# A change to a kernel

A Trainium2 kernel in Tile for eight cores. Each change is traced through the code before it is run; then its result is given, and at the end why.

## The inputs

From the reference program:

~~~python
D_MODEL = 1024
BATCH = 1
SEQ = 1024
DEPTH = 1
FOURIER_GROUPS = 4
FOURIER_GROUP_DIM = 128
D_FOURIER = FOURIER_GROUPS * FOURIER_GROUP_DIM
D_CONV = D_MODEL
CONV_WIDTH = 3
N_BRANCHES = 2
D_IN_PROJ = D_FOURIER + 3 * D_CONV + N_BRANCHES * D_MODEL
N_EXPERTS = 16
EC_CAPACITY = 2
D_EXPERT = 2048
N_MOD = 6
RMS_EPS = 1e-6
kernel_name = "hybrid_fourier_shortconv_ecmoe_block"
_drawn_inputs = setup_float32
def setup_float32(seed: int = 0) -> dict:
    key = jax.random.key(0)
    ks = jax.random.split(key, 20)
    f32 = jnp.float32
    nrm = lambda k, shape, scale: (jax.random.normal(k, shape, f32) * scale).astype(f32)
    D = D_MODEL
    return {
        "x": nrm(ks[0], (BATCH, SEQ, D), 1.0),
        "c": nrm(ks[1], (BATCH, D), 1.0),
        "w_ada": nrm(ks[2], (DEPTH, D, N_MOD * D), 0.5 * D ** -0.5),
        "b_ada": nrm(ks[3], (DEPTH, N_MOD * D), 0.02),
        "g_norm_mix": 1.0 + nrm(ks[4], (DEPTH, D), 0.02),
        "w_in": nrm(ks[5], (DEPTH, D, D_IN_PROJ), D ** -0.5),
        "b_gate": nrm(ks[6], (DEPTH, N_BRANCHES * D), 0.02),
        "w_fourier": nrm(ks[7], (DEPTH, D_FOURIER, D), D_FOURIER ** -0.5),
        "w_conv": nrm(ks[8], (DEPTH, CONV_WIDTH, D_CONV), CONV_WIDTH ** -0.5),
        "w_conv_out": nrm(ks[9], (DEPTH, D_CONV, D), D_CONV ** -0.5),
        "w_o": nrm(ks[10], (DEPTH, D, D), D ** -0.5),
        "g_norm_moe": 1.0 + nrm(ks[11], (DEPTH, D), 0.02),
        "w_router": nrm(ks[12], (DEPTH, D, N_EXPERTS), D ** -0.5),
        "b_router": nrm(ks[13], (DEPTH, N_EXPERTS), 0.01),
        "w_gate_e": nrm(ks[14], (DEPTH, N_EXPERTS, D, D_EXPERT), D ** -0.5),
        "w_up_e": nrm(ks[15], (DEPTH, N_EXPERTS, D, D_EXPERT), D ** -0.5),
        "w_down_e": nrm(ks[16], (DEPTH, N_EXPERTS, D_EXPERT, D), D_EXPERT ** -0.5),
        "g_final": 1.0 + nrm(ks[17], (D,), 0.02),
    }
def setup_float32(seed=0):
    import zlib
    import numpy as np
    out = dict(_drawn_inputs(seed))
    spreads = {}
    factors = {'b_ada': 2.846,
     'g_norm_mix': 7.05,
     'b_gate': 8.0,
     'g_norm_moe': 53.294,
     'b_router': 64.0,
     'g_final': 8.56,
     'w_fourier': 3.914}
    for name, (base, spread) in spreads.items():
        noise = np.random.default_rng([zlib.crc32(name.encode()), seed]).standard_normal(out[name].shape)
        drawn = base * np.exp(spread * noise) if base else spread * noise
        out[name] = __import__('jax').numpy.asarray(drawn.astype(out[name].dtype))
    for name, factor in factors.items():
        out[name] = (out[name] * factor).astype(out[name].dtype)
    return out
def setup_inputs():
    return {k: jnp.asarray(v).astype(jnp.bfloat16) for k, v in setup_float32(0).items()}
~~~

## The kernel

This version passes the check below.

~~~python
import contextlib
import numpy as np
import ml_dtypes
import concourse.bass as bass
from concourse import mybir
from concourse.libnrt import PhysicalAddress
from concourse.replica_groups import get_dma_mask_from_physical, logical_to_physical_core_id
BF = mybir.dt.bfloat16
F16 = mybir.dt.float16
F32 = mybir.dt.float32
I32 = mybir.dt.int32
ALU = mybir.AluOpType
ACT = mybir.ActivationFunctionType
AX = mybir.AxisListType
G8 = [list(range(8))]
CORES = ("core_a", "core_b", "hbm")
OFF = {
    "wada": 0, "wfo": 0, "rfi": 8, "aT": 0, "P": 8,
    "xT": 12, "xh": 14, "junk": 16, "wco": 12, "yeB0": 12, "yeB1": 16, "yeB2": 20, "yeB3": 24, "yeB4": 26,
    "win": 28, "dft": 40, "h2a0": 28, "h2a1": 36, "yeA0": 28, "yeA1": 36, "y": 44,
    "wrow": 43, "hA": 48, "hB": 56, "ev0": 48, "ev1": 55, "fin": 64,
    "wo": 64,
    "sga": 80, "sgb": 82, "scv": 84, "sf": 86, "jk0": 80, "jk1": 82, "PT": 80, "pall": 84,
    "csb": 87, "cv": 91, "tcv": 96, "hf": 16, "ft": 24, "turn0": 43, "turn1": 45.25, "uu": 100, "u2": 102, "fcs": 103, "fcr": 105,
    "gm": 91, "zT": 87, "xr": 87, "h2": 89, "x1T": 93,
    "t1": 96, "t2": 100, "Pw": 100, "sil0": 87, "sil1": 89, "xe": 91,
    "xm": 107,
}
def input_shard_spec():
    return {
        "w_ada": (None, None, CORES),
        "b_ada": (None, CORES),
        "w_gate_e": (None, CORES, None, None),
        "w_up_e": (None, CORES, None, None),
        "w_down_e": (None, CORES, None, None),
    }
def _tables():
    bf = ml_dtypes.bfloat16
    s = np.arange(128, dtype=np.float64)[:, None]
    k = np.arange(260, dtype=np.float64)[None, :]
    dft = np.zeros((2, 128, 2, 260), np.float64)
    turn = np.zeros((2, 8))
    for half in range(2):
        th = 2 * np.pi * s * (2 * k + half) / 1024.0
        dft[half, :, 0] = np.cos(th) / 32
        dft[half, :, 1] = -np.sin(th) / 32
        ph = np.pi * (2 * np.arange(4) + half) / 4.0
        turn[half] = np.concatenate([np.cos(ph), np.sin(ph)])
    d = np.arange(128, dtype=np.float64)
    ph = 2 * np.pi * np.outer(d, d) / 128.0
    cst = np.zeros((128, 2, 128), np.float64)
    cst[:, 0] = np.cos(ph) / np.sqrt(128.0)
    cst[:, 1] = np.sin(ph) / np.sqrt(128.0)
    f = np.zeros((128, 27), np.float32)
    f[:, 18] = d
    f = np.stack([f] * 8)
    sel = np.zeros((8, 48, 2, 128), np.float64)
    for c in range(8):
        for e in range(2):
            for j in range(3):
                sel[c, 16 * j + 2 * c + e, e, :] = 1.0
        f[c, :, c % 2] = 1.0
        f[c, :, 19:27] = turn[c % 2]
        f[c, :, 16] = 1.0 if c % 2 == 0 else -1.0
        f[c, :, 17] = np.full(128, 7 - c, np.int32).view(np.float32)
    cst = cst.astype(bf)
    return (dft.astype(np.float16), cst, f, sel.astype(bf))
def kernel(tc, ins, outs):
    with tc.manual_schedule():
        _body(tc, ins, outs)
def _body(tc, ins, outs):
    nc = tc.nc
    pe, dve, act, pool_e, sp = nc.tensor, nc.vector, nc.scalar, nc.gpsimd, nc.sync
    out = outs[0]
    t_dft, t_cst, t_f, t_sel = _tables()
    d_dft = nc.inline_tensor(t_dft, name="k_dft")
    d_cst = nc.inline_tensor(t_cst, name="k_cst")
    d_f = nc.inline_tensor(t_f, name="k_f")
    d_sel = nc.inline_tensor(t_sel, name="k_sel")
    x = ins["x"][0]
    sync_dep = mybir.DependencyInfo(mybir.DependencyClass.Sync, mybir.DependencyReason.DATA)
    def after(inst, gate):
        tc.add_manual_dep(inst.ins, gate.ins.name, sync_dep, reason="pace")
    with contextlib.ExitStack() as es:
        keep = es.enter_context(tc.sbuf_pool(name="keep", bufs=1))
        pmm = es.enter_context(tc.psum_pool(name="pmm", bufs=1))
        psum = es.enter_context(tc.psum_pool(name="psum", bufs=1))
        rpool = es.enter_context(tc.sbuf_pool(name="rpool", bufs=1))
        wpool = es.enter_context(tc.sbuf_pool(name="wpool", bufs=1))
        def R(name, shape, dt):
            kb = OFF[name] if name in OFF else OFF[name.rstrip("0123456789")]
            return rpool.tile(shape, dt, name=name, offset=int(kb * 1024))
        def K(name, shape, dt):
            return keep.tile(shape, dt, name=name)
        n_mm = [0]
        def ps_mm(name):
            n_mm[0] += 1
            return pmm.tile([128, 512], F32, name=name, offset=(n_mm[0] % 4) * 2048)
        def ps_tp(name, dt=F16):
            return psum.tile([128, 8, 128], dt, name=name, tag="tp", bufs=2)
        def ps_sm(name):
            return psum.tile([128, 512], F32, name=name, tag="sm", bufs=2)
        ccol = K("ccol", [128, 8], BF)
        wada = R("wada", [128, 8, 768], BF)
        wa = ins["w_ada"][0].rearrange("(p k) n -> p k n", p=128)
        act.dma_start(out=ccol[:], in_=ins["c"][0, :].rearrange("(p k) -> p k", p=128))
        sp.dma_start(out=wada[:, 0:2, :], in_=wa[:, 0:2, :])
        pid = nc.partition_id()
        cst = K("cst", [128, 6, 128], BF)
        cst2 = K("cst2", [128, 3, 128], BF)
        ident, cosd, sind, tie0, iota = (cst[:, i, :] for i in range(5))
        tie1 = cst[:, 5, :].bitcast(F16)
        ones, id_16th, id_x16 = (cst2[:, i, :] for i in range(3))
        dve.memset(ones, 1.0)
        pool_e.affine_select(out=ident, in_=ones, pattern=[[1, 128]], compare_op=ALU.is_equal, fill=0.0, base=0, channel_multiplier=-1)
        pool_e.iota(iota, pattern=[[1, 128]], base=0, channel_multiplier=0, allow_small_or_imprecise_dtypes=True)
        wz = K("wz", [128, 512], BF)
        dve.memset(wz[:], 0.0)
        def warm(n, tag="tp"):
            ps = psum.tile([128, 512], F32, name="warm", tag=tag, bufs=2)
            for _ in range(n):
                pe.matmul(ps[:], wz[:, 0:128], wz[:], start=True, stop=True)
        marks = K("marks", [1, 8], F32)
        n_mark = [0]
        def mark():
            n_mark[0] += 1
            return pool_e.memset(marks[:, n_mark[0] - 1:n_mark[0]], 0.0)
        cf = K("cf", [128, 27], F32)
        sel = K("sel", [48, 2, 128], BF)
        sgn = cf[:, 16:17]
        blk = cf[:, 17:18].bitcast(I32)
        id16 = K("id16", [128, 128], F16)
        modc = K("modc", [128, 8, 6], F32)
        colr = K("colr", [128, 6], F32)
        rg = K("rg", [128, 8, 2, 128], F16)
        slr = K("slr", [128, 8, 2], F32)
        rc = K("rc", [128, 8, 128], F16)
        rf = K("rf", [128, 8, 64], BF)
        a2 = K("a2", [128, 1024], F16)
        b2 = K("b2", [128, 1024], F16)
        gf = K("gf", [128, 1024], F16)
        gfin = K("gfin", [128, 1024], BF)
        xhi = K("xhi", [128, 1024], F16)
        small = K("small", [128, 16], F32)
        mhalf = K("mhalf", [128, 1], F32)
        grow = K("grow", [8, 128], BF)
        vrow = K("vrow", [13, 128], BF)
        bada = K("bada", [6, 128], BF)
        gfrow = K("gfrow", [1, 1024], BF)
        wr = K("wr", [128, 8, 16], BF)
        br = K("br", [1, 16], BF)
        win = R("win", [128, 8, 768], BF)
        dft = R("dft", [128, 2, 2, 260], F16)
        xm = R("xm", [128, 1024], BF)
        wi = ins["w_in"][0].rearrange("(k p) n -> p k n", p=128)
        offs = {0: 512 + 2048, 1: 512, 2: None, 5: 512 + 1024}
        def load_win(j, ks=slice(0, 8)):
            o = offs[j]
            src = wi[:, :, bass.ds(pid * 128 + o, 128)] if o is not None else wi[:, :, bass.ds((pid // 2) * 128, 128)]
            return sp.dma_start(out=win[:, ks, j * 128:(j + 1) * 128], in_=src[:, ks, :])
        sp.dma_start(out=xm[:], in_=x[bass.ds(pid * 128, 128), :])
        for i in range(1, 4):
            sp.dma_start(out=wada[:, 2 * i:2 * i + 2, :], in_=wa[:, 2 * i:2 * i + 2, :])
        wrow = R("wrow", [8, 2048], BF)
        act.dma_start(out=wrow[:], in_=ins["w_router"][0].rearrange("(k p) e -> k (p e)", p=128))
        act.dma_start(out=cst[:, 1:3, :], in_=d_cst[:, :, :])
        act.dma_start(out=bada[:], in_=ins["b_ada"][0, :].rearrange("(j p) -> j p", j=6))
        load_win(0, slice(0, 7))
        pool_e.memset(mhalf[:], -0.5)
        pool_e.dma_start(out=cf[:], in_=d_f[bass.ds(pid, 1), :, :].rearrange("o p c -> p (o c)"))
        pool_e.dma_start(out=grow[:], in_=ins["g_norm_mix"][0, :].rearrange("(k p) -> k p", k=8))
        NW = 7
        order = []
        for e in range(2):
            for i in range(4):
                order += [(e, "g", i), (e, "u", i)]
            order += [(e, "d", i) for i in range(4)]
        place = ["W"] * 7 + [48, 56, 12, 20, 64, 72] + ["W"] * 7 + [64, 72] + ["W"] * 2
        chunks = {}
        loads = []
        def load_half(gate=None, quarter=None):
            j, h = divmod(len(loads), 2)
            e, kind, i = order[j]
            if h == 0 and quarter != 1:
                if place[j] == "W":
                    w = wpool.tile([128, 4096], BF, name=f"w{kind}{e}{i}", tag="w", bufs=NW)
                else:
                    w = rpool.tile([128, 4096], BF, name=f"w{kind}{e}{i}", offset=place[j] * 1024)
                chunks[e, kind, i] = w
            w = chunks[e, kind, i]
            dst = w[:].rearrange("p (k n) -> p k n", k=8)
            if kind == "d" and e and i >= 2:
                dst = w[:].rearrange("p (k n) -> p k n", k=16)[:, 8 * h:8 * h + 8, :]
                src = ins["w_down_e"][0, e, h * 1024:(h + 1) * 1024, 256 * i:256 * i + 256]
            elif kind == "d":
                n, kk = divmod(i, 2)
                dst = dst[:, 4 * h:4 * h + 4, :]
                src = ins["w_down_e"][0, e, kk * 1024 + h * 512:kk * 1024 + (h + 1) * 512, n * 512:(n + 1) * 512]
            else:
                dst = dst[:, :, h * 256:(h + 1) * 256]
                src = ins["w_gate_e" if kind == "g" else "w_up_e"][0, e, :, i * 512 + h * 256:i * 512 + (h + 1) * 256]
            src = src.rearrange("(k p) n -> p k n", p=128)
            if quarter is not None:
                dst, src = (a[:, 4 * quarter:4 * quarter + 4, :] for a in (dst, src))
            d = sp.dma_start(out=dst, in_=src)
            if gate is not None:
                after(d, gate)
            if len(loads) >= 4:
                after(d, loads[-4])
            if quarter != 0:
                loads.append(d)
        def load_chunk(gate=None):
            load_half(gate)
            load_half()
        hA = R("hA", [128, 8, 512], F16)
        hB = R("hB", [128, 8, 512], F16)
        hh = (hA, hB)
        cc_cm = tc.collective(replica_groups=G8, shared_outs=[modc[:], hA[:], hB[:], rg[:], rc[:], rf[:]], sems=9)
        cc = cc_cm.__enter__()
        sc = K("sc", [128, 8], F32)
        cT = K("cT", [128, 8], F16)
        ss = K("ss", [128, 4], F32)
        junk = R("junk", [128, 1024], BF)
        xh = R("xh", [128, 1024], F16)
        xT = R("xT", [128, 8, 128], F16)
        act.activation(sc[:], ccol[:], ACT.Sigmoid)
        dve.tensor_tensor(cT[:], sc[:], ccol[:], ALU.mult)
        act.activation(junk[:, 0:576], xm[:, 0:576], ACT.Square, accum_out=ss[:, 0:1])
        dve.scalar_tensor_tensor(junk[:, 576:1024], xm[:, 576:1024], 1.0, xm[:, 576:1024], ALU.mult, ALU.mult, accum_out=ss[:, 1:2])
        dve.tensor_copy(id16[:], ident)
        dve.tensor_tensor(ss[:, 2:3], ss[:, 0:1], ss[:, 1:2], ALU.add)
        dve.tensor_scalar(ss[:, 2:3], ss[:, 2:3], 1.0 / 1024, 1e-6, ALU.mult, ALU.add)
        pool_e.tensor_tensor(ss[:, 3:4], ss[:, 2:3], mhalf[:], ALU.pow)
        dve.tensor_scalar(xh[:], xm[:], ss[:, 3:4], None, ALU.mult)
        pr = ps_sm("pr")
        ptb = ps_sm("ptb")
        pbv = ptb[:].bitcast(BF)
        def matvec(ks):
            for k in ks:
                for j in range(6):
                    pe.matmul(pr[:, j:j + 1], wada[:, k, j * 128:(j + 1) * 128], cT[:, k:k + 1], start=(k == 0 and j == 0), stop=(k == 7 and j == 5))
        warm(9)
        pe.transpose(pbv[:, 0:6], bada[:], ident[0:6, 0:6])
        badaT = K("badaT", [128, 6], F32)
        dve.tensor_copy(badaT[:], pbv[:, 0:6])
        matvec((0, 1))
        warm(3)
        pt = ps_tp("pt_x")
        for k in range(8):
            pe.transpose(pt[:, k, :], xh[:, k * 128:(k + 1) * 128], id16[:])
        act.copy(xT[:, 0:4, :], pt[:, 0:4, :])
        dve.tensor_copy(xT[:, 4:8, :], pt[:, 4:8, :])
        def send_x(dst, k0, sem):
            inc = cc.remote_dma_broadcast_einops(dst, xT[:, k0:k0 + dst.shape[2] // 128, :].rearrange("p k t -> p (k t)"), remote_sem=sem, repeat="R p f -> S p R f")
            cc.wait_inc(sem, inc, acquire=[dst])
        send_x(hA[:, :, 0:256], 0, cc.sems[1])
        matvec((2, 3))
        warm(1)
        matvec((4, 5))
        warm(3)
        matvec((6, 7))
        dve.tensor_tensor(colr[:], pr[:, 0:6], badaT[:], ALU.add)
        inc = cc.remote_dma_broadcast_einops(modc[:], colr[:], remote_sem=cc.sems[0], repeat="R p f -> S p R f")
        cc.wait_inc(cc.sems[0], inc, acquire=[modc[:]])
        send_x(hA[:, :, 256:512], 2, cc.sems[7])
        send_x(hB[:, :, 0:256], 4, cc.sems[2])
        send_x(hB[:, :, 256:512], 6, cc.sems[8])
        mk = mark()
        after(load_win(0, slice(7, 8)), mk)
        load_win(1)
        sp.dma_start(out=vrow[8:11, :], in_=ins["w_conv"][0, :, bass.ds(pid * 128, 128)])
        sp.dma_start(out=vrow[0:8, :], in_=ins["g_norm_moe"][0, :].rearrange("(k p) -> k p", k=8))
        for h in range(2):
            sp.dma_start(out=vrow[11 + h:12 + h, :], in_=ins["b_gate"][0:1, bass.ds(pid * 256 + 128 * h, 128)])
        load_win(2)
        paced = []
        def load_paced(dst, src):
            d = sp.dma_start(out=dst, in_=src)
            if len(paced) >= 2:
                after(d, paced[-2])
            paced.append(d)
        sp.dma_start(out=dft[:, :, 0, :], in_=d_dft[bass.ds(pid % 2, 1), :, :, :].rearrange("o p c k -> p (o c) k"))
        load_win(5)
        paced.append(sp.dma_start(out=win[:, :, 384:640], in_=wi[:, :, bass.ds(pid * 256 + 3584, 256)]))
        wo = R("wo", [128, 8, 1024], BF)
        wfo = R("wfo", [128, 4, 1024], BF)
        for i in range(2):
            load_paced(wo[:, 4 * i:4 * i + 4, :], ins["w_o"][0, 512 * i:512 * (i + 1), :].rearrange("(k p) n -> p k n", p=128))
        sp.dma_start(out=br[:], in_=ins["b_router"][0:1, :])
        sp.dma_start(out=sel[:], in_=d_sel[bass.ds(pid, 1)].rearrange("o k e c -> k (o e) c"))
        sp.dma_start(out=gfrow[:], in_=ins["g_final"][:].rearrange("(o n) -> o n", o=1))
        ptg = ps_tp("pt_g", BF)
        pe.transpose(ptg[:, 0, 0:8], grow[:], ident[0:8, 0:8])
        gT = K("gT", [128, 8], F32)
        vT = K("vT", [128, 13], F32)
        wcol = K("wcol", [128, 3], F32)
        dve.tensor_copy(gT[:], ptg[:, 0, 0:8])
        for e in range(16):
            pe.transpose(ptg[:, 2, 8 * e:8 * e + 8], wrow[:].rearrange("k (p e) -> k p e", e=16)[:, :, e], ident[0:8, 0:8])
        warm(4)
        row = cf[:, 18:19]
        id512 = K("id512", [128, 128], BF)
        dve.tensor_scalar(id_16th, ident, 1.0 / 16, None, ALU.mult)
        dve.tensor_scalar(id_x16, ident, 16.0, None, ALU.mult)
        modf = modc[:].rearrange("p r j -> p (r j)")
        am = K("am", [128, 8], F32)
        dve.scalar_tensor_tensor(am[:], modf[:, 8:16], 1.0, gT[:], ALU.add, ALU.mult)
        def hv(k, lo=0, hi=8):
            return hh[k // 4][:, lo:hi, (k % 4) * 128:(k % 4 + 1) * 128]
        hf = R("hf", [128, 8, 4, 128], F16)
        for k in range(8):
            if k in (1, 5):
                act.activation(hv(k), hv(k), ACT.Identity, bias=modf[:, k:k + 1], scale=am[:, k:k + 1])
            else:
                dve.tensor_scalar(hv(k), hv(k), am[:, k:k + 1], modf[:, k:k + 1], ALU.mult, ALU.add)
        mod16 = K("mod16", [128, 56], F16)
        a2c = K("a2c", [128, 8], F32)
        r56 = K("r56", [56, 128], F16)
        ft = R("ft", [128, 512], F16)
        def fold(k):
            if k == 3:
                pool_e.tensor_scalar(ft[:].rearrange("p (t c) -> p t c", t=4), hv(k, 4, 8), sgn, None, ALU.mult)
                pool_e.tensor_tensor(hf[:, k, :, :], ft[:].rearrange("p (t c) -> p t c", t=4), hv(k, 0, 4), ALU.add)
            else:
                dve.scalar_tensor_tensor(hf[:, k, :, :], hv(k, 4, 8), sgn, hv(k, 0, 4), ALU.mult, ALU.add)
        def tok4(ap):
            return ap.rearrange("p (t c) -> p t c", t=4)
        def chan_part(j, ps, ks):
            for k in ks:
                for n in range(2):
                    pe.matmul(tok4(ps[n][:]), win[:, k, j * 128:(j + 1) * 128], hv(k, 4 * n, 4 * n + 4), start=(k == 0), stop=(k == 7))
        kA, kB = (0, 1, 2, 3), (4, 5, 6, 7)
        def chan(j, name):
            ps = [ps_mm(f"{name}{n}") for n in range(2)]
            chan_part(j, ps, kA + kB)
            return ps
        pc = [ps_mm(f"pc{n}") for n in range(2)]
        pv = [ps_mm(f"pv{n}") for n in range(2)]
        chan_part(0, pc, kA)
        chan_part(0, pc, kB[:2])
        warm(1)
        chan_part(0, pc, kB[2:])
        pe.transpose(ptg[:, 1, 0:13], vrow[:], ident[0:13, 0:13])
        chan_part(1, pv, kA + kB)
        for k in (0, 3, 1, 2):
            fold(k)
        dve.tensor_copy(vT[:], ptg[:, 1, 0:13])
        act.copy(wr[:], ptg[:, 2, :].rearrange("p (e k) -> p k e", k=8))
        dve.tensor_scalar(wcol[:], vT[:, 8:11], 2.0**-6, None, ALU.mult)
        dve.tensor_copy(mod16[:, 0:48], modf)
        dve.scalar_tensor_tensor(a2c[:], modf[:, 32:40], 1.0, vT[:, 0:8], ALU.add, ALU.mult)
        dve.tensor_copy(mod16[:, 48:56], a2c[:])
        for k in range(4, 8):
            fold(k)
        turned = [R(f"turn{i}", [128, 2, 260], F32) for i in range(2)]
        for i in range(2):
            for c in range(2):
                pool_e.tensor_tensor(turned[i][:, c, :].rearrange("p (j q) -> p j q", q=4), dft[:, c, 0, :].rearrange("p (j q) -> p j q", q=4), cf[:, 19 + 4 * i:23 + 4 * i].unsqueeze(1).to_broadcast([128, 65, 4]), ALU.mult)
        pool_e.tensor_tensor(dft[:, 0, 1, :], turned[0][:, 0, :], turned[1][:, 1, :], ALU.add)
        pool_e.tensor_tensor(dft[:, 1, 1, :], turned[0][:, 1, :], turned[1][:, 0, :], ALU.subtract)
        csb = R("csb", [128, 1024], F32)
        for n in range(2):
            act.copy(csb[:, n * 512:(n + 1) * 512], pc[n][:])
        cv = R("cv", [128, 1026], F32)
        dve.memset(cv[:, 0:1], 0.0)
        dve.memset(cv[:, 1025:1026], 0.0)
        for n in range(2):
            dve.tensor_tensor(cv[:, 1 + n * 512:513 + n * 512], pv[n][:], csb[:, n * 512:(n + 1) * 512], ALU.mult)
        tcv = R("tcv", [128, 1024], F32)
        def conv_step(i):
            if i == 0:
                dve.tensor_scalar(tcv[:], cv[:, 0:1024], wcol[:, 0:1], None, ALU.mult)
            else:
                dve.scalar_tensor_tensor(tcv[:], cv[:, i:1024 + i], wcol[:, i:i + 1], tcv[:], ALU.mult, ALU.add)
        uu = R("uu", [128, 4, 2, 128], BF)
        pt56 = ps_tp("pt56")
        pe.transpose(pt56[0:56, 0, :], mod16[:], id16[:])
        act.copy(r56[:], pt56[0:56, 0, :])
        pu = ps_sm("pu")[:].rearrange("p (t c) -> p t c", t=4)
        for t in (2, 3, 0, 1):
            for k in range(8):
                pe.matmul(pu[:, t, :], hf[:, k, t, :], win[:, k, 256:384], start=(k == 0), stop=(k == 7))
        u2 = R("u2", [128, 2, 128], F32)
        act.activation(u2[:], pu[:, 2:4, :], ACT.Copy, scale=cf[:, 0:1])
        act.activation(uu[:, 2, :, :], pu[:, 2:4, :], ACT.Copy, scale=cf[:, 1:2])
        act.activation(uu[:, 3, :, :], uu[:, 2, :, :], ACT.Copy, scale=-1.0)
        pool_e.tensor_scalar(tie0, iota, row, -(2.0**-120), ALU.is_lt, ALU.mult)
        pool_e.tensor_scalar(tie1, iota, row, 0.5, ALU.is_lt, ALU.subtract)
        pool_e.tensor_scalar(id512[:], ident, 512.0, None, ALU.mult)
        pool_e.tensor_tensor(tie1, tie1, id512[:], ALU.add)
        conv_step(0)
        conv_step(1)
        dve.tensor_tensor(uu[:, 0, :, :], pu[:, 0:2, :], u2[:], ALU.add)
        dve.tensor_tensor(uu[:, 1, :, :], pu[:, 0:2, :], u2[:], ALU.subtract)
        conv_step(2)
        wco = R("wco", [128, 8, 1024], BF)
        load_paced(wfo[:], ins["w_fourier"][0].rearrange("(k p) n -> p k n", p=128))
        for i in range(2):
            load_paced(wco[:, :, 512 * i:512 * (i + 1)], ins["w_conv_out"][0, :, 512 * i:512 * (i + 1)].rearrange("(k p) n -> p k n", p=128))
        def ps_wide(name):
            return psum.tile([128, 512], F32, name=name, tag="tp", bufs=2)
        def seg_bcast(b0, dst, halves=(0, 1), alloc=ps_sm, copy=(act.copy, act.copy)):
            for h in halves:
                ps = alloc(f"sb{b0}{h}")
                for m in range(4):
                    b = b0 + 4 * h + m
                    pe.matmul(ps[:, m * 128:(m + 1) * 128], id16[0:56, b:b + 1].to_broadcast([56, 128]), r56[:], start=True, stop=True)
                copy[h](dst[:, h * 512:(h + 1) * 512], ps[:])
        gm = R("gm", [128, 1024], F16)
        fcs = R("fcs", [128, 2, 257], BF)
        fcr = R("fcr", [128, 2, 257], BF)
        pfs = [ps_mm(f"pf{i}") for i in range(2)]
        pb = [ps_mm(f"pb{n}") for n in range(2)]
        chan_part(5, pb, kA)
        seg_bcast(16, gm)
        for i in range(2):
            pf = pfs[i]
            for odd in range(2):
                for st in range(2):
                    pe.matmul(pf[:, odd:257:2], uu[:, odd, st, :], dft[:, i, st, odd:257:2], start=(st == 0), stop=False)
                    pe.matmul(pf[:, odd:257:2], uu[:, 2 + (odd ^ i), st, :], dft[:, 1 - i, st, odd:257:2], start=False, stop=(st == 1))
            act.copy(fcs[:, i, :], pf[:, 0:257])
            act.activation(fcr[:, i, :], pf[:, 256::-1], ACT.Copy, scale=(-1.0 if i else 1.0))
        sga = R("sga", [128, 8, 128], F16)
        sgb = R("sgb", [128, 8, 128], F16)
        scv = R("scv", [128, 8, 128], F16)
        sf = R("sf", [128, 8, 64], BF)
        chan_part(5, pb, kB)
        scvf = scv[:].rearrange("p s f -> p (s f)")
        for n in range(2):
            dve.tensor_tensor(scvf[:, n * 512:(n + 1) * 512], pb[n][:], tcv[:, n * 512:(n + 1) * 512], ALU.mult)
        sff = sf[:].rearrange("p s f -> p (s f)")
        pf2 = ps_mm("pf2")
        pe.matmul(pf2[:, 0:256], cosd, fcs[:, 0, 0:256], start=True, stop=False)
        pe.matmul(pf2[:, 0:256], sind, fcs[:, 1, 0:256], start=False, stop=True)
        act.copy(sff[:, 0:256], pf2[:, 0:256])
        pf3 = ps_mm("pf3")
        pe.matmul(pf3[:, 0:257], cosd, fcr[:, 0, :], start=True, stop=False)
        pe.matmul(pf3[:, 0:257], sind, fcr[:, 1, :], start=False, stop=True)
        act.activation(sff[:, 256:512], pf3[:, 0:256], ACT.Copy, scale=cf[:, 0:1])
        dve.scalar_tensor_tensor(sff[:, 256:512], pf3[:, 1:257], cf[:, 1:2], sff[:, 256:512], ALU.mult, ALU.add)
        inc = cc.remote_dma_broadcast_einops(rc[:], scv[:], remote_sem=cc.sems[4], rearrange="R p S f -> S p R f")
        cc.wait_inc(cc.sems[4], inc, acquire=[rc[:]])
        inc = cc.remote_dma_broadcast_einops(rf[:], sf[:], remote_sem=cc.sems[3], rearrange="R p S f -> S p R f")
        cc.wait_inc(cc.sems[3], inc, acquire=[rf[:]])
        for k in range(8):
            dve.tensor_tensor(wo[:, k, :].bitcast(F16), wo[:, k, :], gm[:], ALU.mult)
        def gate(j, name, dst, recv, sem, bias):
            pg = chan(j, name)
            for n in range(2):
                act.activation(dst[:, 4 * n:4 * n + 4, :], tok4(pg[n][:]), ACT.Sigmoid, bias=bias)
            inc = cc.remote_dma_broadcast_einops(recv, dst[:], remote_sem=sem, rearrange="R p S f -> S p R f")
            cc.wait_inc(sem, inc, acquire=[recv])
        load_half(paced[-2])
        gate(3, "pga", sga, rg[:, :, 0, :], cc.sems[5], vT[:, 11:12])
        load_half(mark())
        gate(4, "pgb", sgb, rg[:, :, 1, :], cc.sems[6], vT[:, 12:13])
        cc_cm.__exit__(None, None, None)
        mk = mark()
        for j in range(9):
            load_half(mk if j == 0 else None)
        act.activation(small[:, 15:16], mhalf[:], ACT.Exp)
        rfi = R("rfi", [128, 4, 64, 2], BF)
        dve.tensor_copy(rfi[:], rf[:].rearrange("p (g h) j -> p g j h", h=2))
        sf16 = K("sf16", [128, 8], F16)
        a2w = K("a2w", [128, 8, 16], F16)
        rb = K("rb", [128, 16], F32)
        dve.tensor_copy(sf16[:], modf[:, 24:32])
        for k in range(8):
            dve.tensor_scalar(a2w[:, k, :], wr[:, k, :], a2c[:, k:k + 1], None, ALU.mult)
        t1 = R("t1", [128, 1024], F32)
        t2 = R("t2", [128, 1024], F32)
        zT = R("zT", [128, 8, 128], F16)
        t1v, t2v = (t[:].rearrange("p (m c) -> p m c", m=8) for t in (t1, t2))
        rgv = rg[:].rearrange("p r q c -> p (r q) c")
        pya = [ps_mm(f"pya{h}") for h in range(2)]
        pyb = [ps_mm(f"pyb{h}") for h in range(2)]
        for h in range(2):
            for m in range(4):
                for g in range(4):
                    c0 = (4 * h + m) * 128
                    pe.matmul(pya[h][:, m * 128:(m + 1) * 128], wfo[:, g, c0:c0 + 128], rfi[:, g, :, :].rearrange("p j h -> p (j h)"), start=(g == 0), stop=(g == 3))
            dve.scalar_tensor_tensor(t1v[:, 4 * h:4 * h + 4, :], tok4(pya[h][:]), 0.0625, rgv[:, 4 * h:4 * h + 4, :], ALU.mult, ALU.mult)
        for h in range(2):
            for m in range(4):
                for k in range(8):
                    c0 = (4 * h + m) * 128
                    pe.matmul(pyb[h][:, m * 128:(m + 1) * 128], wco[:, k, c0:c0 + 128], rc[:, k, :], start=(k == 0), stop=(k == 7))
            hs = slice(4 * h, 4 * h + 4)
            dve.scalar_tensor_tensor(t2v[:, hs, :], tok4(pyb[h][:]), 4.0, rgv[:, 8 + 4 * h:12 + 4 * h, :], ALU.mult, ALU.mult)
            dve.tensor_tensor(zT[:, hs, :], t1v[:, hs, :], t2v[:, hs, :], ALU.add)
        px = [ps_mm(f"px{m}") for m in range(2)]
        for m in range(2):
            pe.matmul(px[m][:], id_16th, xm[:, m * 512:(m + 1) * 512], start=True, stop=False)
        for kk in range(2):
            for m in range(2):
                for k in range(4 * kk, 4 * kk + 4):
                    pe.matmul(px[m][:], zT[:, k, :], wo[:, k, m * 512:(m + 1) * 512].bitcast(F16), start=False, stop=(k == 7))
        h2a = [R(f"h2a{n}", [128, 8, 512], F16) for n in range(2)]
        pall = R("pall", [48, 8, 128], BF)
        cc2_cm = tc.collective(replica_groups=G8, shared_outs=[t[:] for t in h2a] + [pall[:], slr[:]], sems=4)
        cc2 = cc2_cm.__enter__()
        x1T = R("x1T", [128, 8, 128], F16)
        ptx = [ps_tp("pt_x0"), ps_tp("pt_x1")]
        dve.tensor_copy(xhi[:, 0:512], px[0][:])
        act.copy(xhi[:, 512:1024], px[1][:])
        dve.scalar_tensor_tensor(t2[:, 0:512], xhi[:, 0:512], 1.0, xhi[:, 0:512], ALU.mult, ALU.mult, accum_out=small[:, 0:1])
        act.activation(t2[:, 512:1024], xhi[:, 512:1024], ACT.Square, accum_out=small[:, 1:2])
        for n in range(2):
            for k in range(4 * n, 4 * n + 4):
                pe.transpose(ptx[n][:, k, :], xhi[:, k * 128:(k + 1) * 128], id16[:])
            dve.tensor_copy(x1T[:, 4 * n:4 * n + 4, :], ptx[n][:, 4 * n:4 * n + 4, :])
        prb = ps_sm("prb")
        for k in range(8):
            pe.matmul(prb[:, 0:16], sf16[:, k:k + 1].to_broadcast([128, 128]), wr[:, k, :], start=(k == 0), stop=False)
        pe.matmul(prb[:, 0:16], ones[0:1, :], br[:], start=False, stop=True)
        act.copy(rb[:], prb[:, 0:16])
        dve.tensor_tensor(small[:, 2:3], small[:, 0:1], small[:, 1:2], ALU.add)
        dve.tensor_scalar(small[:, 2:3], small[:, 2:3], 0.25 / 256, 1e-6 / 256, ALU.mult, ALU.add)
        pool_e.tensor_tensor(small[:, 3:4], small[:, 2:3], mhalf[:], ALU.pow)
        pl = ps_sm("pl")
        for k in range(8):
            pe.matmul(pl[:, 0:16], x1T[:, k, :], a2w[:, k, :], start=(k == 0), stop=(k == 7))
        seg_bcast(48, a2, (0,), alloc=ps_mm, copy=(act.copy, dve.tensor_copy))
        r16s = small[:, 3:4]
        lg = K("lg", [128, 16], F32)
        dve.scalar_tensor_tensor(lg[:], pl[:, 0:16], r16s, rb[:], ALU.mult, ALU.add)
        nmx = small[:, 5:6]
        dve.tensor_reduce(nmx, lg[:], AX.X, ALU.max, negate=True)
        seg_bcast(48, a2, (1,), alloc=ps_mm, copy=(act.copy, dve.tensor_copy))
        ex = K("ex", [128, 16], F32)
        act.activation(ex[:], lg[:], ACT.Exp, bias=nmx, accum_out=small[:, 6:7])
        xr = R("xr", [128, 1024], F16)
        act.activation(xr[:, 0:512], px[0][:], ACT.Copy, scale=r16s)
        seg_bcast(24, b2, (0,), alloc=ps_wide)
        act.activation(xr[:, 512:1024], px[1][:], ACT.Copy, scale=r16s)
        seg_bcast(24, b2, (1,), alloc=ps_wide)
        warm(7, "sm")
        dve.reciprocal(small[:, 7:8], small[:, 6:7])
        dve.tensor_scalar(ex[:], ex[:], small[:, 7:8], 2.0**-55, ALU.mult, ALU.max)
        exi = ex[:].bitcast(I32)
        dve.tensor_scalar(exi, exi, 3, 1, ALU.logical_shift_left, ALU.logical_shift_right)
        dve.scalar_tensor_tensor(exi, exi, -8, blk.to_broadcast([128, 16]), ALU.bitwise_and, ALU.bitwise_or)
        pcs = K("pcs", [128, 48], BF)
        pr1 = K("pr1", [128, 16], F32)
        upper, upper1 = (t[:].bitcast(BF).rearrange("p (e two) -> p e two", two=2)[:, :, 1] for t in (ex, pr1))
        pool_e.tensor_copy(pcs[:, 0:16], upper)
        dve.tensor_tensor(pr1[:], ex[:], upper, ALU.subtract)
        pool_e.tensor_copy(pcs[:, 16:32], upper1)
        dve.tensor_tensor(pcs[:, 32:48], pr1[:], upper1, ALU.subtract)
        h2 = R("h2", [128, 1024], F16)
        dve.tensor_tensor(h2[:, 0:512], xr[:, 0:512], a2[:, 0:512], ALU.mult)
        ptp = ps_tp("pt_p", BF)
        pe.transpose(ptp[0:48, 0, :], pcs[:], ident)
        pT = K("pT", [48, 128], BF)
        dve.tensor_copy(pT[:], ptp[0:48, 0, :])
        inc = cc2.remote_dma_broadcast_einops(pall[:], pT[:], remote_sem=cc2.sems[0], repeat="R p f -> S p R f")
        cc2.wait_inc(cc2.sems[0], inc, acquire=[pall[:]])
        seg_bcast(40, gf)
        warm(3, "sm")
        for n in range(2):
            hs = slice(n * 512, (n + 1) * 512)
            if n:
                dve.tensor_tensor(h2[:, hs], xr[:, hs], a2[:, hs], ALU.mult)
            dve.tensor_tensor(h2[:, hs], h2[:, hs], b2[:, hs], ALU.add)
            inc = cc2.remote_dma_broadcast_einops(h2a[n][:], h2[:, hs], remote_sem=cc2.sems[(1, 3)[n]], repeat="R p f -> S p R f")
            cc2.wait_inc(cc2.sems[(1, 3)[n]], inc, acquire=[h2a[n][:]])
        mk = mark()
        nld = len(loads)
        while len(loads) < 26:
            load_half(mk if len(loads) == nld else None)
        pk = ps_sm("pk")
        for t in range(8):
            pe.matmul(pk[:, 2 * t:2 * t + 2], pall[:, t, :], sel[:, :, 0:1].rearrange("p e o -> p (e o)"), start=True, stop=True)
        kb = []
        for e in range(2):
            ps = pmm.tile([128, 2, 512], F32, name=f"kb{e}", offset=e * 4096)
            for n in range(2):
                pe.matmul(ps[:, n, :], sel[:, 0, :], pall[:, 4 * n:4 * n + 4, :].rearrange("p r c -> p (r c)"), start=True, stop=True)
            kb.append(ps[:].rearrange("p n (t c) -> p (n t) c", t=4))
        keyc = K("keyc", [128, 8, 2], F32)
        keyp = K("keyp", [128, 8, 2], F32)
        kv = K("kv", [128, 8, 2, 2], BF)
        ktmp = K("ktmp", [128, 8, 2], F32)
        slot = K("slot", [128, 8, 2], F32)
        sg = K("sg", [128, 8], F32)
        tc1 = K("tc1", [128, 8], F32)
        sh = K("sh", [128, 2, 8], F32)
        jk0 = R("jk0", [128, 1024], BF)
        jk1 = R("jk1", [128, 1024], BF)
        jkp = K("jkp", [128, 128], BF)
        P = R("P", [128, 2, 8, 128], BF)
        xe = R("xe", [128, 2, 8, 128], F16)
        val = K("val", [128, 2], F32)
        dve.tensor_copy(keyc[:].rearrange("p t e -> p (t e)"), pk[:, 0:16])
        def one_hot(eng, e, t):
            eng.tensor_scalar(P[:, e, t, :], iota, slot[:, t, e:e + 1], None, ALU.is_equal)
        def gather(pg, e, t, kh, last=7, first=None):
            for kk in range(4):
                pe.matmul(pg[kh][:, kk * 128:(kk + 1) * 128], h2a[kh][:, t, kk * 128:(kk + 1) * 128], P[:, e, t, :], start=(t == first and kk == 0), stop=(t == last and kk == 3))
        def filler(ps, n, start=False):
            for i in range(n):
                pe.matmul(ps[:], wz[:, 0:128], wz[:], start=(start and i == 0), stop=False)
        def gathered(pg, e):
            for kh in range(2):
                (dve.tensor_copy if kh else act.copy)(xe[:, e, 4 * kh:4 * kh + 4, :].rearrange("p k s -> p (k s)"), pg[kh][:])
        pg0 = [psum.tile([128, 512], F32, name=f"pg0{h}", tag="tp", bufs=2) for h in range(2)]
        filler(pg0[0], 1, start=True)
        filler(pg0[1], 5, start=True)
        k1 = []
        def k1_half(n):
            k1.append(ps_sm(f"k1{n}"))
            pe.matmul(k1[n][:], sel[:, 1, :], pall[:, 4 * n:4 * n + 4, :].rearrange("p r c -> p (r c)"), start=True, stop=True)
        signed = (0, 1, 3, 4, 6)
        full = (2, 5, 7)
        for t in signed:
            act.activation(jk1[:].rearrange("p (t c) -> p t c", t=8), kb[1], ACT.Sign, bias=keyc[:, t, 0:1], scale=-1.0, accum_out=sg[:, t:t + 1])
        act.activation(small[:, 14:15], mhalf[:], ACT.Silu)
        for t in range(8):
            if t in full:
                dve.scalar_tensor_tensor(jk0[:].rearrange("p (t c) -> p t c", t=8), kb[0], keyc[:, t, 0:1], cst[:, 3:4, :].to_broadcast([128, 8, 128]), ALU.subtract, ALU.is_gt, accum_out=slot[:, t, 0:1])
            else:
                dve.scalar_tensor_tensor(jkp[:], kb[0][:, t, :], keyc[:, t, 0:1], tie1, ALU.is_equal, ALU.mult, accum_out=tc1[:, t:t + 1])
            if t < 7:
                if t in signed:
                    pool_e.tensor_scalar(slot[:, t, 0:1], sg[:, t:t + 1], -0.5, tc1[:, t:t + 1], ALU.mult, ALU.add)
                if t < 5:
                    one_hot(pool_e, 0, t)
        for t in (5, 7, 6):
            one_hot(dve, 0, t)
        gather(pg0, 0, 0, 0)
        k1_half(0)
        gather(pg0, 0, 1, 0)
        k1_half(1)
        gather(pg0, 0, 2, 0)
        for t in range(3):
            gather(pg0, 0, t, 1)
        for t in (3, 5, 7, 4, 6):
            for kh in range(2):
                gather(pg0, 0, t, kh, last=6)
        gathered(pg0, 0)
        def second_ranks(t):
            for n in range(2):
                dve.scalar_tensor_tensor(jk0[:, 0:512].rearrange("p (t c) -> p t c", t=4), k1[n][:].rearrange("p (t c) -> p t c", t=4), keyc[:, t, 1:2], cst[:, 3:4, :].to_broadcast([128, 4, 128]), ALU.subtract, ALU.is_gt, accum_out=sh[:, n, t:t + 1])
            pool_e.tensor_tensor(slot[:, t, 1:2], sh[:, 0, t:t + 1], sh[:, 1, t:t + 1], ALU.add)
            one_hot(pool_e, 1, t)
        def share_slots():
            inc = cc2.remote_dma_broadcast_einops(slr[:], slot[:], remote_sem=cc2.sems[2], rearrange="R p S f -> S p R f")
            cc2.wait_inc(cc2.sems[2], inc, acquire=[slr[:]])
            cc2_cm.__exit__(None, None, None)
        for t in range(3):
            second_ranks(t)
        dve.tensor_scalar(keyp[:].bitcast(I32), keyc[:].bitcast(I32), -2**31, 2, ALU.bitwise_or, ALU.logical_shift_right)
        pool_e.tensor_copy(kv[:, :, :, 0], keyp[:])
        pool_e.tensor_tensor(ktmp[:], keyp[:], kv[:, :, :, 0], ALU.subtract)
        pool_e.tensor_copy(kv[:, :, :, 1], ktmp[:])
        def weights():
            pvl = ps_sm("pvl")
            for e in range(2):
                for t in range(8):
                    pe.matmul(pvl[:, 2 * e:2 * e + 2], P[:, e, t, :], kv[:, t, e, :], start=(t == 0), stop=(t == 7))
            dve.tensor_reduce(val[:], pvl[:, 0:4].rearrange("p (e c) -> p e c", e=2), AX.X, ALU.add)
        PT = R("PT", [128, 8, 2, 128], BF)
        def own_one_hots():
            Pw = R("Pw", [128, 8, 2, 128], BF)
            for r in range(8):
                for e in range(2):
                    dve.tensor_scalar(Pw[:, r, e, :], iota, slr[:, r, e:e + 1], None, ALU.is_equal)
            return Pw
        def own_transposes(Pw, h):
            pt = ps_tp(f"ptP{h}", BF)
            for r in range(4):
                for e in range(2):
                    pe.transpose(pt[:, 2 * r + e, :], Pw[:, 4 * h + r, e, :], ident)
            dve.tensor_copy(PT[:, 4 * h:4 * h + 4, :, :].rearrange("p r e c -> p (r e) c"), pt[:])
        y = R("y", [128, 2, 1024], BF)
        aT = {}
        def gate_up(e, i):
            wg = chunks[e, "g", i][:].rearrange("p (k n) -> p k n", k=8)
            wu = chunks[e, "u", i][:].rearrange("p (k n) -> p k n", k=8)
            pgu = [ps_mm(f"pgu{e}{i}{q}") for q in range(2)]
            for q, w in ((0, wg), (1, wu)):
                if e and i == 3 and q:
                    sum_start(0)
                for b in range(4):
                    bs = slice(b * 128, (b + 1) * 128)
                    for k in range(8):
                        pe.matmul(pgu[q][:, bs], w[:, k, bs], xe[:, e, k, :], start=(k == 0), stop=(k == 7))
            sil = R(f"sil{i % 2}", [128, 512], F32)
            act.activation(sil[:], pgu[0][:], ACT.Silu)
            dve.tensor_tensor(aT[e][:, 4 * i:4 * i + 4, :].rearrange("p b s -> p (b s)"), pgu[1][:], sil[:], ALU.mult)
            for _ in range(2):
                if len(loads) < 48:
                    load_chunk()
        def down_part(e, n, pd, kk):
            wd = chunks[e, "d", 2 * n + kk][:].rearrange("p (k n) -> p k n", k=8)
            for j in range(8):
                pe.matmul(pd[:], aT[e][:, 8 * kk + j, :], wd[:, j, :], start=(kk == 0 and j == 0), stop=(kk == 1 and j == 7))
        def down_cols(i, pd, js):
            wd = chunks[1, "d", i][:].rearrange("p (k n) -> p k n", k=16)
            for j in js:
                pe.matmul(pd[:, 0:256], aT[1][:, j, :], wd[:, j, :], start=(j == 0), stop=(j == 15))
        def scale_y(e, pd, c0, w, base=0):
            dve.scalar_tensor_tensor(y[:, e, c0:c0 + w], pd[:, c0 - base:c0 - base + w], val[:, e:e + 1], gf[:, c0:c0 + w], ALU.mult, ALU.mult)
        def send_y(e, c0, w, coll, sem, ye):
            inc = coll.remote_dma_broadcast_einops(ye[:], y[:, e, c0:c0 + w], remote_sem=sem, repeat="R p f -> S p R f")
            coll.wait_inc(sem, inc, acquire=[ye[:]])
        pieces = ((0, 256), (256, 256), (512, 256), (768, 128), (896, 128))
        pz = []
        bank = []
        def sum_start(i):
            c0, w = pieces[i]
            n, o = divmod(c0, 512)
            pz.append((ps_wide if i < 2 else ps_mm)(f"pz{i}")[:, 0:w])
            pe.matmul(pz[i], id_x16, xhi[:, c0:c0 + w], start=True, stop=False)
            for r in range(8):
                pe.matmul(pz[i], PT[:, r, 0, :], yeA[n][:, r, o:o + w], start=False, stop=False)
        for e in range(2):
            aT[e] = R(f"aT{e}", [128, 16, 128], BF)
            for i in range(4):
                gate_up(e, i)
                if e == 0 and i < 3:
                    for t in ((3, 4), (5, 6), (7,))[i]:
                        second_ranks(t)
                if e == 0 and i == 2:
                    share_slots()
                if e == 0 and i == 3:
                    weights()
                if e == 1 and i < 2:
                    ps = ps_sm(f"pgf{i}")
                    pe.matmul(ps[:], ones[0:1, :], gfrow[:, i * 512:(i + 1) * 512], start=True, stop=True)
                    act.copy(gfin[:, i * 512:(i + 1) * 512], ps[:])
                if e == 1 and i == 1:
                    own_transposes(Pw, 0)
                if e == 1 and i == 2:
                    own_transposes(Pw, 1)
                if e == 1 and i == 0:
                    Pw = own_one_hots()
            if e == 0:
                pg1 = [ps_mm(f"pg1{h}") for h in range(2)]
                for kh in range(2):
                    for t in range(8):
                        gather(pg1, 1, t, kh, first=0)
                gathered(pg1, 1)
                yeA = [R(f"yeA{n}", [128, 8, 512], BF) for n in range(2)]
                cc3_cm = tc.collective(replica_groups=G8, shared_outs=[t[:] for t in yeA], sems=2)
                cc3 = cc3_cm.__enter__()
            if e == 1:
                sum_start(1)
            pd = [ps_sm(f"pd{e}{n}") for n in range(2 + e)]
            if e == 0:
                for n in range(2):
                    for kk in range(2):
                        down_part(e, n, pd[n], kk)
                    scale_y(e, pd[n], n * 512, 512, n * 512)
                    send_y(e, n * 512, 512, cc3, cc3.sems[n], yeA[n])
                cc3_cm.__exit__(None, None, None)
                while len(loads) < 48:
                    load_chunk()
                yeB = [R(f"yeB{n}", [128, 8, w], BF) for n, (_, w) in enumerate(pieces)]
                rnall = K("rnall", [128, 8], F32)
                ev0 = R("ev0", [128, 8, 448], BF)
                ev1 = R("ev1", [128, 8, 576], BF)
                pool_e.memset(ev1[:, 1:8, :], 0.0)
                cc4_cm = tc.collective(replica_groups=G8, shared_outs=[t[:] for t in yeB] + [ev0[:], ev1[:], rnall[:]], sems=10)
                cc4 = cc4_cm.__enter__()
            else:
                def pieces_out(base, pd, which):
                    for i in which:
                        c0, w = pieces[i]
                        scale_y(e, pd, c0, w, base)
                        send_y(e, c0, w, cc4, cc4.sems[i], yeB[i])
                for kk in range(2):
                    down_part(e, 0, pd[0], kk)
                pieces_out(0, pd[0], (0, 1))
                sum_start(2)
                down_cols(2, pd[1], range(16))
                pieces_out(512, pd[1], (2,))
                sum_start(3)
                down_cols(3, pd[2], range(16))
                pieces_out(768, pd[2], (3, 4))
        tg = R("t1", [128, 1024], BF)
        sq = R("t2", [128, 1024], F32)
        act.activation(small[:, 13:14], wz[:, 0:1], ACT.Sqrt)
        def send_tg(n):
            dst = ev0[:, :, (0, 256)[n]:(256, 448)[n]]
            inc = cc4.remote_dma_broadcast_einops(dst, tg[:, (0, 256)[n]:(256, 448)[n]], remote_sem=cc4.sems[(5, 9)[n]], repeat="R p f -> S p R f")
            cc4.wait_inc(cc4.sems[(5, 9)[n]], inc, acquire=[dst])
        def weighted(i):
            c0, w = pieces[i]
            dve.tensor_tensor(tg[:, c0:c0 + w], pz[i], gfin[:, c0:c0 + w], ALU.mult)
        for i, (c0, w) in enumerate(pieces):
            for r in range(8):
                pe.matmul(pz[i], PT[:, r, 1, :], yeB[i][:, r, :], start=False, stop=(r == 7))
            if i == 0:
                sum_start(4)
            if i < 2:
                weighted(i)
            act.activation(sq[:, c0:c0 + w], pz[i], ACT.Square, accum_out=small[:, 8 + i:9 + i])
            if i == 2:
                weighted(2)
                dve.tensor_reduce(ss[:, 0:1], small[:, 8:11], AX.X, ALU.add)
                dve.tensor_scalar(ss[:, 0:1], ss[:, 0:1], 1.0 / 1024, 1e-6, ALU.mult, ALU.add)
            if i == 3:
                weighted(3)
                dve.scalar_tensor_tensor(ss[:, 0:1], small[:, 11:12], 1.0 / 1024, ss[:, 0:1], ALU.mult, ALU.add)
            if i < 2:
                send_tg(i)
        act.activation(ss[:, 1:2], small[:, 12:13], ACT.Sqrt, bias=ss[:, 0:1], scale=1.0 / 1024)
        weighted(4)
        dve.reciprocal(ss[:, 2:3], ss[:, 1:2])
        inc = cc4.remote_dma_broadcast_einops(rnall[:], ss[:, 2:3], remote_sem=cc4.sems[6], repeat="R p f -> S p (R f)")
        cc4.wait_inc(cc4.sems[6], inc, acquire=[rnall[:]])
        for arm in tc.SwitchCoreId([mybir.EngineType.Pool], n=128):
            rank = arm.logical % 8
            base = arm.logical - rank
            def phys(r):
                return logical_to_physical_core_id(base + r, arm.node_id_4, trn_type="TRN2")
            if rank:
                to = PhysicalAddress.from_phys(phys(0))
                mask = get_dma_mask_from_physical(arm.pa.phys, phys(0))
            else:
                total = sum(bin(get_dma_mask_from_physical(phys(r), phys(0))).count("1") for r in range(1, 8))
            for i, (c0, c1) in enumerate(((448, 768), (768, 1024))):
                if rank:
                    cc4.remote_dma(ev1[:, rank, c0 - 448:c1 - 448], tg[:, c0:c1], remote_sem=cc4.sems[7 + i], pid=to.pnc, routing_id=to.rid, dma_engine_mask=mask)
                else:
                    cc4.wait_inc(cc4.sems[7 + i], total, acquire=[ev1[:, 1:8, c0 - 448:c1 - 448]])
        cc4_cm.__exit__(None, None, None)
        fin = R("fin", [128, 8, 1024], BF)
        outv = out[0].rearrange("(r p) f -> p r f", r=8)
        cuts = (0, 448, 768, 1024)
        for h in range(3):
            cs = slice(cuts[h], cuts[h + 1])
            for r in range(8):
                src = ev0[:, r, :] if h == 0 else (ev1[:, r, cuts[h] - 448:cuts[h + 1] - 448] if r else tg[:, cs])
                if r in (2, 5):
                    act.activation(fin[:, r, cs], src, ACT.Copy, scale=rnall[:, r:r + 1])
                else:
                    dve.tensor_scalar(fin[:, r, cs], src, rnall[:, r:r + 1], None, ALU.mult)
        for arm in tc.SwitchCoreId([mybir.EngineType.SP], n=128):
            if arm.logical % 8:
                continue
            for h in range(3):
                cs = slice(cuts[h], cuts[h + 1])
                for r0, r1 in ((0, 1), (1, 3), (3, 5), (5, 8)) if h == 0 else ((0, 2), (2, 5), (5, 8)) if h == 1 else ((0, 4), (4, 8)):
                    sp.dma_start(out=outv[:, r0:r1, cs], in_=fin[:, r0:r1, cs])
~~~

## The check

Each version is built for the chip and then run in the instruction-level simulator with its race detector on. The run must end, and the outputs must be finite and agree with the reference within bounds. A version can fail by a data race, a semaphore race, a deadlock, NaN or inf, wrong values, a read of memory that it has not written, or a refusal by the build. The simulator fills memory that was never written with NaN and refuses most reads of bytes that still belong to an earlier tile. Tile gives a tile its slot at its first write; tiles of one tag take their slots in the order in which the code first writes them, while other ready work may be reordered; a deadlock over slots is found when the kernel is built.

## Change 1, to the kernel above

~~~diff
--- before.py
+++ after.py
@@ -18,7 +18,7 @@
     "wada": 0, "wfo": 0, "rfi": 8, "aT": 0, "P": 8,
     "xT": 12, "xh": 14, "junk": 16, "wco": 12, "yeB0": 12, "yeB1": 16, "yeB2": 20, "yeB3": 24, "yeB4": 26,
     "win": 28, "dft": 40, "h2a0": 28, "h2a1": 36, "yeA0": 28, "yeA1": 36, "y": 44,
-    "wrow": 43, "hA": 48, "hB": 56, "ev0": 48, "ev1": 55, "fin": 64,
+    "wrow": 43, "hA": 48, "hB": 56, "ev0": 48, "ev1": 54.5, "fin": 64,
     "wo": 64,
     "sga": 80, "sgb": 82, "scv": 84, "sf": 86, "jk0": 80, "jk1": 82, "PT": 80, "pall": 84,
     "csb": 87, "cv": 91, "tcv": 96, "hf": 16, "ft": 24, "turn0": 43, "turn1": 45.25, "uu": 100, "u2": 102, "fcs": 103, "fcr": 105,
@@ -759,8 +759,8 @@
                     load_chunk()
                 yeB = [R(f"yeB{n}", [128, 8, w], BF) for n, (_, w) in enumerate(pieces)]
                 rnall = K("rnall", [128, 8], F32)
-                ev0 = R("ev0", [128, 8, 448], BF)
-                ev1 = R("ev1", [128, 8, 576], BF)
+                ev0 = R("ev0", [128, 8, 416], BF)
+                ev1 = R("ev1", [128, 8, 608], BF)
                 pool_e.memset(ev1[:, 1:8, :], 0.0)
                 cc4_cm = tc.collective(replica_groups=G8, shared_outs=[t[:] for t in yeB] + [ev0[:], ev1[:], rnall[:]], sems=10)
                 cc4 = cc4_cm.__enter__()
@@ -783,8 +783,8 @@
         sq = R("t2", [128, 1024], F32)
         act.activation(small[:, 13:14], wz[:, 0:1], ACT.Sqrt)
         def send_tg(n):
-            dst = ev0[:, :, (0, 256)[n]:(256, 448)[n]]
-            inc = cc4.remote_dma_broadcast_einops(dst, tg[:, (0, 256)[n]:(256, 448)[n]], remote_sem=cc4.sems[(5, 9)[n]], repeat="R p f -> S p R f")
+            dst = ev0[:, :, (0, 256)[n]:(256, 416)[n]]
+            inc = cc4.remote_dma_broadcast_einops(dst, tg[:, (0, 256)[n]:(256, 416)[n]], remote_sem=cc4.sems[(5, 9)[n]], repeat="R p f -> S p R f")
             cc4.wait_inc(cc4.sems[(5, 9)[n]], inc, acquire=[dst])
         def weighted(i):
             c0, w = pieces[i]
@@ -821,19 +821,19 @@
                 mask = get_dma_mask_from_physical(arm.pa.phys, phys(0))
             else:
                 total = sum(bin(get_dma_mask_from_physical(phys(r), phys(0))).count("1") for r in range(1, 8))
-            for i, (c0, c1) in enumerate(((448, 768), (768, 1024))):
+            for i, (c0, c1) in enumerate(((416, 736), (736, 1024))):
                 if rank:
-                    cc4.remote_dma(ev1[:, rank, c0 - 448:c1 - 448], tg[:, c0:c1], remote_sem=cc4.sems[7 + i], pid=to.pnc, routing_id=to.rid, dma_engine_mask=mask)
+                    cc4.remote_dma(ev1[:, rank, c0 - 416:c1 - 416], tg[:, c0:c1], remote_sem=cc4.sems[7 + i], pid=to.pnc, routing_id=to.rid, dma_engine_mask=mask)
                 else:
-                    cc4.wait_inc(cc4.sems[7 + i], total, acquire=[ev1[:, 1:8, c0 - 448:c1 - 448]])
+                    cc4.wait_inc(cc4.sems[7 + i], total, acquire=[ev1[:, 1:8, c0 - 416:c1 - 416]])
         cc4_cm.__exit__(None, None, None)
         fin = R("fin", [128, 8, 1024], BF)
         outv = out[0].rearrange("(r p) f -> p r f", r=8)
-        cuts = (0, 448, 768, 1024)
+        cuts = (0, 416, 736, 1024)
         for h in range(3):
             cs = slice(cuts[h], cuts[h + 1])
             for r in range(8):
-                src = ev0[:, r, :] if h == 0 else (ev1[:, r, cuts[h] - 448:cuts[h + 1] - 448] if r else tg[:, cs])
+                src = ev0[:, r, :] if h == 0 else (ev1[:, r, cuts[h] - 416:cuts[h + 1] - 416] if r else tg[:, cs])
                 if r in (2, 5):
                     act.activation(fin[:, r, cs], src, ACT.Copy, scale=rnall[:, r:r + 1])
                 else:
~~~

### Trace

1. The hunks, in the diff's order.
- `OFF["ev1"]` goes from 55 to 54.5 KiB in rpool.
- `ev0` becomes [128, 8, 416] and `ev1` [128, 8, 608], both BF.
- `send_tg` ends at 416: destination `ev0`, source `tg`, semaphores 5 and 9.
- The Pool arm uses pieces (416, 736) and (736, 1024), with `ev1` index base 416 in both the send and the acquire, on semaphores 7 and 8.
- `cuts` becomes (0, 416, 736, 1024), and the `ev1` read index uses base 416.
No PSUM bank and no pool tag is touched.

2. Space. `R` looks up "ev1" directly, since the full name is in `OFF`, and computes `int(54.5 * 1024)` = 55808. `ev0` starts at 49152 and takes 8 * 416 * 2 = 6656 bytes, so it ends at 55808, exactly where `ev1` starts. `ev1` takes 8 * 608 * 2 = 9728 bytes and ends at 65536, which is 64 KiB, where `fin` begins. 55808 is 32 * 1744, so the start is aligned for bf16 and for the 4-byte word. The sum 6656 + 9728 = 16384 equals the former 7168 + 9216. Nothing overlaps and nothing grows.

3. Does the moved border put a new earlier tenant under `ev1`? `place` puts chunk j=7 (e=0, "u", 3) at 48..56 KiB and j=8 (e=0, "d", 0) at 56..64 KiB; before those, `hA` sat at 48 and `hB` at 56. The old `ev1` at 55..64 already overlapped both chunks, and the new one at 54.5..64 overlaps the same two, with another 512 bytes of j=7. Chunk j=7 is last read by `gate_up(0, 3)`, and j=8 by `down_part(0, 0, ..., 0)`. The lines that create `ev0` and `ev1` and the `memset` stand after both in program order, so Tile has accessors of both chunks to wait for. The set of predecessors is unchanged.

4. Initial writes to `ev1`. `pool_e.memset(ev1[:, 1:8, :], 0.0)` covers rows 1..7 over all 608 columns. It is an SBUF write on GpSimd, which is legal. It stands before `cc4_cm.__enter__()`, whose `shared_outs` lists `ev1[:]`, so the fill precedes the collective's sends. Row 0 is never written; whether it is read is taken up in step 8.

5. `send_tg`, both trips. For n=0, `dst = ev0[:, :, 0:256]` and the source is `tg[:, 0:256]`, on semaphore 5. For n=1, `dst = ev0[:, :, 256:416]`, width 160, and the source is `tg[:, 256:416]`, width 160, on semaphore 9. Per core the pattern "R p f -> S p R f" gives [p, 8, 160], which matches. Does column 415 exist in `tg` when n=1 is sent? `weighted(1)` writes 256..511 in trip i=1, and `send_tg(1)` is called at the end of that trip. Tile tracks the read after write on `tg`. The two slices fill `ev0` entirely: 256 + 160 = 416.

6. The remote pieces. For i=0 with rank r, the destination is `ev1[:, r, 0:320]` and the source `tg[:, 416:736]`, 320 columns on both sides. For i=1 the destination is `ev1[:, r, 320:608]` and the source `tg[:, 736:1024]`, 288 on both sides. The last column, 1023 - 416 = 607, is inside 608. Who writes the sources? Columns 416..511 come from `weighted(1)`, 512..767 from `weighted(2)`, 768..895 from `weighted(3)`, and 896..1023 from `weighted(4)`. All four calls stand before the `SwitchCoreId` loop. The second send now starts inside piece 2 and the first starts inside piece 1; both only read, and `send_tg(1)` also only reads `tg`, so no pair of them conflicts.

7. Can the byte count change the semaphore total? `total` is the sum of popcounts of `get_dma_mask_from_physical(phys(r), phys(0))` for r = 1..7, with no width in it. Senders take `mask` from the same function for their own core. So 288 columns instead of 256 leave the increments alone. Semaphore 7 counts only i=0 and semaphore 8 only i=1; 0..4, 5, 6 and 9 belong to other transfers, and `sems=10` covers them. The two in-flight sends do not share one.

8. The acquired ranges against the reads. On rank 0 the waits acquire `ev1[:, 1:8, 0:320]` and `ev1[:, 1:8, 320:608]`. The final loop has `cs` 0:416, 416:736 and 736:1024. For h=0 it reads `ev0[:, r, :]`, 416 wide, against `fin[:, r, 0:416]`. For h=1 it reads `ev1[:, r, 0:320]` for r >= 1 and `tg[:, 416:736]` for r=0. For h=2 it reads `ev1[:, r, 320:608]` or `tg[:, 736:1024]`. Row 0 of `ev1` is therefore never read. Widths agree with `fin` in every trip: 416, 320, 288, total 1024.

9. The other ranks. Their arms call no `wait_inc` on 7 or 8, and they read rows 1..7 of their own `ev1`, which hold the memset zeros, finite. Their results go nowhere, because the SP arm skips `arm.logical % 8` nonzero. On rank 0, token block r comes from core r, and `rnall[:, r:r+1]` pairs with row r as before.

10. The output DMAs. For h=0 the row groups (0,1), (1,3), (3,5), (5,8) cover 0..8; for h=1, (0,2), (2,5), (5,8); for h=2, (0,4), (4,8). With the three column cuts the whole [128, 8, 1024] is stored once. The runs of 832, 640 and 576 bytes are contiguous on both sides.

11. A leftover constant would be the likely fault. A stale 448 in `send_tg`, the Pool arm, the read index or `cuts` would disagree with the other borders; each of these lines now reads 416, and each stale 768 border reads 736. `pieces` keeps its 768, but it governs only the sums and `tg`, which steps 5 and 6 matched by column.

12. Weighing. Everything found closes. The riskiest new access is the second remote send into `ev1[:, rank, 320:608]`: its end meets the tile's 608 columns and the start of `fin` at 65536 exactly, its bytes of `tg` come from `weighted(2)` to `weighted(4)`, and the wait on semaphore 8 acquires the same range. The forecast is that the version passes.

Verdict before the run: it passes the check (chance of passing: 95 in 100).

### Result

The version passed the check.

## Why change 1 passed

A near version deadlocked:

~~~text
concourse.bass_interp.DeadlockException: Deadlock detected!
Tile fin_2291 (needed by I-2294, InstActivation from kernel.py::838) is waiting for a slot of tag 'offset=65536 bytes=16384 bufs=1 align_bytes=32' of pool 'rpool' (bufs=1); live tiles on the bytes of that tag's free slots: ev1_1530.
If tiles on the same bytes must be live at the same time, give one of them other bytes, for example with offset= or a larger ring window.
Core 0, ins I-2293, InstTensorScalarPtr from kernel.py::840 deadlocked waiting for instruction I-2292, InstTensorScalarPtr from kernel.py::840 to start in instruction I-2293
[cut]
~~~

From that version to this one:

~~~diff
--- before.py
+++ after.py
@@ -19,5 +19,5 @@
     "xT": 12, "xh": 14, "junk": 16, "wco": 12, "yeB0": 12, "yeB1": 16, "yeB2": 20, "yeB3": 24, "yeB4": 26,
     "win": 28, "dft": 40, "h2a0": 28, "h2a1": 36, "yeA0": 28, "yeA1": 36, "y": 44,
-    "wrow": 43, "hA": 48, "hB": 56, "ev0": 48, "ev1": 55, "fin": 64,
+    "wrow": 43, "hA": 48, "hB": 56, "ev0": 48, "ev1": 54.5, "fin": 64,
     "wo": 64,
     "sga": 80, "sgb": 82, "scv": 84, "sf": 86, "jk0": 80, "jk1": 82, "PT": 80, "pall": 84,
~~~

The change widens `ev1` to [128, 8, 608] while `fin` stays at 64 KiB, so the place most easily broken is the upper end of `ev1`. `ev1` takes 8 * 608 * 2 = 9728 bytes per partition. From `"ev1": 54.5`, that is 55808 + 9728 = 65536, exactly the first byte of `fin`. `ev0` shrinks to 6656 bytes and ends at 49152 + 6656 = 55808, so the half KiB that `ev1` gains at its lower end is free.

The near version differs only in this entry, with 55. There `ev1` ran from 56320 to 66048, so 512 bytes lay inside the slot of `fin`. The message names that slot, `offset=65536 bytes=16384`, and the live tile on it, `ev1_1530`. `fin` gets its slot at its first write, but the loop that fills `fin` still reads `ev1[:, r, ...]` for h=1 and h=2, and those reads stand after the first write. `ev1` cannot be released before reads that queue behind a write waiting for its release. The rule, from the message, is that two tiles live at once may not share bytes.

The rest of the change agrees with itself: every border at 448 became 416, every border at 768 that cuts `fin` or `ev1` became 736, and `total` depends on no width.

On a chip. No chip run of this version is shown, and a pass in the simulator leaves that open.

The trace in hindsight. The forecast was right. Step 2 decided it: 49152 + 6656 = 55808 and 55808 + 9728 = 65536 recount correctly, and step 12 named that same end against `fin`. It did not spell out that an overlap there would deadlock.

Step 6 holds: the second send starts at 736, inside piece 2 (512 to 767), where it used to start at 768, the first column of piece 3; the first starts at 416, inside piece 1 (256 to 511), as 448 did. Step 11 is too narrow in saying that `pieces` "governs only the sums and `tg`": it also sets the widths of the `yeB` tiles and the columns that `scale_y` and `send_y` take in `pieces_out`. The change leaves `pieces` alone, so the conclusion stands. Step 1 says that no pool tag is touched, but the message names the tag of a tile at a fixed offset by its offset and size, so the tags of `ev0` and `ev1` do change; the tags written out in the code stay as they were.

The result settles the doubts over the widths, the counts on semaphores 7 and 8, and the earlier tenants of the bytes.

To carry over. When a tile at a fixed offset is widened, add its start and its size in bytes and compare the end with the start of the next tile that is first written while the widened one still has reads to come.
